# A change to a kernel

A Trainium2 kernel in raw Bass. Each change is traced through the code before it is run; then its result is given, and at the end why.

## The inputs

From the reference program:

~~~python
D_MODEL = 1024
BATCH = 1
SEQ = 512
DEPTH = 1
MIX_WIDTH = D_MODEL
ATT_WIDTH = MIX_WIDTH // 2
ATT_HEAD_DIM = 64
ATT_HEADS = ATT_WIDTH // ATT_HEAD_DIM
ROT_DIM = ATT_HEAD_DIM // 4
ROPE_THETA = 500000.0
MOBA_BLOCK = 256
MOBA_TOPK = 3
Q_CHUNK = 128
MLSTM_WIDTH = MIX_WIDTH - ATT_WIDTH
MLSTM_HEADS = 4
MLSTM_HEAD_DIM = MLSTM_WIDTH // MLSTM_HEADS
MLSTM_CHUNK = 64
CONV_WIDTH = 4
NORM_EPS = 1e-6
IN_SPLITS = (ATT_WIDTH,) * 4 + (MLSTM_WIDTH,) * 5 + (MLSTM_HEADS,) * 2
kernel_name = 'hybrid_moba_mlstm_block'
_drawn_inputs = setup_inputs
def setup_inputs(seed: int = 0) -> dict:
    key = jax.random.key(seed)
    ks = jax.random.split(key, 12)
    f32 = jnp.float32
    nrm = lambda k, shape: jax.random.normal(k, shape, f32)
    in_cols = sum(IN_SPLITS)
    return {
        'x': nrm(ks[0], (BATCH, SEQ, D_MODEL)),
        'pre_norm_g': 1.0 + 0.05 * nrm(ks[1], (DEPTH, D_MODEL)),
        'w_in': nrm(ks[2], (DEPTH, D_MODEL, in_cols)) * D_MODEL ** -0.5,
        'mlstm_i_bias': 0.1 * nrm(ks[3], (DEPTH, MLSTM_HEADS)),
        'mlstm_f_bias': jnp.linspace(3.0, 6.0, MLSTM_HEADS, dtype=f32)[None, :] + 0.01 * nrm(ks[4], (DEPTH, MLSTM_HEADS)),
        'conv_w': nrm(ks[5], (DEPTH, CONV_WIDTH, 2 * MLSTM_WIDTH)) * CONV_WIDTH ** -0.5,
        'conv_b': 0.01 * nrm(ks[6], (DEPTH, 2 * MLSTM_WIDTH)),
        'attn_out_g': 1.0 + 0.05 * nrm(ks[7], (DEPTH, ATT_WIDTH)),
        'mlstm_out_g': 1.0 + 0.05 * nrm(ks[8], (DEPTH, MLSTM_WIDTH)),
        'w_out': nrm(ks[9], (DEPTH, MIX_WIDTH, D_MODEL)) * MIX_WIDTH ** -0.5,
        'post_norm_g': 1.0 + 0.05 * nrm(ks[10], (DEPTH, D_MODEL)),
    }
def setup_inputs(seed=0):
    import zlib
    import numpy as np
    out = dict(_drawn_inputs(seed))
    spreads = {}
    factors = {'mlstm_i_bias': 200.0, 'conv_b': 8.0, 'mlstm_out_g': 12.237, 'attn_out_g': 3.435}
    for name, (base, spread) in spreads.items():
        noise = np.random.default_rng([zlib.crc32(name.encode()), seed]).standard_normal(out[name].shape)
        drawn = base * np.exp(spread * noise) if base else spread * noise
        out[name] = jnp.asarray(drawn.astype(out[name].dtype))
    for name, factor in factors.items():
        out[name] = (out[name] * factor).astype(out[name].dtype)
    return out
~~~

## The kernel

This version passes the check below. Parts that the changes do not touch are left out, as marked.

~~~python
from contextlib import ExitStack
import numpy as np
import concourse.bass as bass
from concourse import mybir
F32 = mybir.dt.float32
F32R = mybir.dt.float32r
ALU = mybir.AluOpType
ACT = mybir.ActivationFunctionType
P = 128
SEQ = 512
D = 1024
NT = SEQ // P
NK = D // P
AW = 512
AH, DH = 8, 64
MH, MD = 4, 128
MV = MD + 2
# ... lines 18 to 39 left out
S_MV, S_MIX, S_AZ, S_AK, S_AQ, S_AV, S_MZ, S_MO, S_OUT = 0, 7, 14, 26, 38, 50, 58, 66, 74
S_Q = (10, 22, 34, 46)
S_QK = S_Q[0]
NSLOT = len(SLOTS)
RAW = 4
RING = 8
AHEAD = 6
X_CHUNKS = ((0, 1), (1, 1), (2, 1), (3, 1), (4, 2), (6, 2))
X_OF = [c for c, (_k, _n) in enumerate(X_CHUNKS) for _ in range(_n)]
X_BEFORE = {0: 0, 1: 1, 2: 2, 3: 3, 4: 4, 5: 5}
WIDE_UNTIL = 4
HALF_SEQ = SEQ // 2
def x_parts(k):
    return k + 2
FIRST_ON_POOL = S_MO
def width(n):
    return MZ_W if S_MZ <= n < S_MZ + NK else AW
def by_blocks(n):
    return S_AK <= n < S_AK + NK or S_AQ <= n < S_AQ + NK
def on_pool(n):
    return n >= FIRST_ON_POOL
R_PRE, R_AG, R_MG, R_CB, R_CW, R_BIAS, R_END = 0, 8, 12, 16, 24, 56, 58
F_X = 0
F_E, F_PM, F_ACC, F_COS, F_SIN, F_U, F_END = 0, 1280, 2304, 3328, 3840, 4352, 5384
F_SM, F_P, F_YA, F_Y = 0, 1024, 2048, 3072
R_MV, R_QK, R_P, R_KT, R_V, R_SIZE = 0, 4160, 6208, 8768, 12864, 16960
R_PT, R_OUT, R_QT = 0, 2048, 4608
P_AT = [0, 512, 896, 1152]
P_END = 1280
NU = NT * AH
UNITS = [("mv", t) for t in range(NT)]
for _h, _g in enumerate(("az", "ak", "aq", "av")):
    UNITS += [("qk", 2 * _h), ("qk", 2 * _h + 1)] + [(_g, t) for t in range(NT)]
UNITS += [(_g, t) for _g in ("mz", "mo") for t in range(NT)]
UNIT_SLOT = {("mv", 3): S_MIX + 3, ("az", 3): S_AZ + 8, ("ak", 3): S_AK + 8, ("av", 3): S_AV + 8, ("aq", 3): S_AQ + 8,
             ("mz", 3): S_MZ + 8, ("mo", 3): S_MO + 8}
UNIT_SLOT.update({("qk", n): S_Q[n // 2] + 2 * (n % 2) + 2 for n in range(2 * MH)})
ST_AT = [S_Q[h] + (10, 8, 8, 8)[h] for h in range(MH)]
PE_ST = {ST_AT[h] + j: (h, j) for h in range(MH) for j in range(NT)}
PE_PV = {ST_AT[h] + NT + t: (h, t) for h in range(MH) for t in range(NT)}
OUT_AT, BACK_AT = (S_AQ + 6, S_AV + 6), (S_AQ + 8, S_AV + 8)
LAST_SLOT = S_MO - 2
# ... lines 82 to 87 stand in the diff
def _event(step, kind, *what):
    EVENTS.setdefault(step, []).append((kind, what))
for _n in range(2):
    _event(_n, "slot", LAST_SLOT + _n)
for _n in range(3):
    _event(_n, "cut", LAST_SLOT + AHEAD + 1 + _n)
for _t in range(NT):
    _event(1 + _t // 2, "mz" if _t >= 2 else "mz_late", _t)
PARTS = {2: 3, 3: 3, 4: 3, 5: 3}
PART_AT = [s for s in range(2, 16) for _ in range(PARTS.get(s, 2))]
OUT_CUTS = {0: 5, 1: 6, 2: 7, 3: 8, 12: 17, 13: 17, 14: 19, 15: 20}
for _n in range(NT):
    for _k in range(NK):
        _at = PART_AT[NK * _n + _k]
        _event(_at, "z_part", _n, _k)
        if _n == NT - 1:
            OUT_CUTS[4 + _k] = _at + 1
    _event(_at + 1, "z", _n)
# ... lines 106 to 112 stand in the diff
    _event(_turn[0], "turn", _n)
def _twos(s):
    return [s + k // 2 for k in range(NK)]
def _apart(s):
    return [s, s, s + 1, s + 1, s + 4, s + 4, s + 5, s + 5]
OUT_ORDER = ((0, 0, _apart(16), 22), (0, 1, _apart(18), 24), (1, 0, _apart(24), 30), (1, 1, _apart(26), 32),
             (2, 0, [32, 32, 33, 33, 34, 34, 35, 35], 36), (2, 1, [35] * 4 + [36] * 4, 37),
             (3, 0, [37] * 4 + [38] * 4, 39), (3, 1, [37] * 4 + [39] * 4, 40))
OUT_OF = {_out[:2]: _n for _n, _out in enumerate(OUT_ORDER)}
for _i, _c, _at, _sum_at in OUT_ORDER:
    if (_i, _c) == (NT - 1, 1):
        for _q in range(2):
            for _k in range(NK):
                _event(_at[_k], "part_q", _q, _k)
            _event(_sum_at + _q, "y_q", _q)
            _event(_sum_at + _q, "y_q_sq", _q)
        continue
    for _k in range(NK):
        _event(_at[_k], "part", _i, _c, _k)
    _event(_sum_at, "y", _i, _c)
    _event(_sum_at, "y_sq", _i, _c)
for _i, (_mean, _end) in enumerate(((25, 26), (33, 34), (38, 38), (41, 41))):
    _event(_mean, "y_fin", _i)
    for _c in range(2):
        _event(_end, "y_end", _i, _c)
for _i in range(NT):
    _s = AH * _i + AH - 1 + LAG_PV
    _late = int(_i < NT - 1)
    _event(_s - 3 + _late, "ya_half", _i)
    _event(_s + 2 * _late, "ya", _i)
    _event(_s + 3 * _late, "ya_sq", _i)
    _event(_s + 1 + 3 * _late, "ya_ms", _i)
    _event(_s + 1 + 4 * _late, "ya_gate", _i)
STEPS = max(EVENTS) + 1
for _s in EVENTS:
    EVENTS[_s].sort(key=lambda e: PRIORITY.index(e[0]))
def _sharers():
    where, last, now = {}, {0: ("mz", 0), 1: ("mz", 1)}, 1
    for s in range(STEPS):
        for kind, what in [e for e in EVENTS.get(s, ()) if e[0] in ("z_part", "part") and e[1][-1] == 0]:
            if kind == "part" and what[0] == NT - 1:
                continue
            user = ("z", what[0]) if kind == "z_part" else ("y", OUT_OF[what[:2]])
            now = 1 - now
            where[user] = (now, last[now])
            last[now] = user
    where["y", OUT_OF[NT - 1, 0]] = (4, ("pt", NU - 2))
    return where
# ... lines 161 to 168 stand in the diff
            return ctx.enter_context(nc.sbuf_tensor(name, shape, dt))
        def sem(name):
            return ctx.enter_context(nc.semaphore(name))
        xT_hi = sb("xT_hi", [P, NK, SEQ], F32R)
        xT_lo = sb("xT_lo", [P, NK, SEQ], F32R)
        w_raw = sb("w_raw", [P, RAW, AW])
        w_hi = sb("w_hi", [P, RING, AW], F32R)
        w_lo = sb("w_lo", [P, RING, AW], F32R)
        farena = sb("farena", [P, F_END])
        rarena = sb("rarena", [P, R_SIZE], F32R)
        silu_az = sb("silu_az", [P, NT, AW])
        gy = sb("gy", [P, 2, NT, AW])
        stage = sb("stage", [P, NT, AW])
        rbc = sb("rbc", [P, SEQ])
        gains = sb("gains", [P, AW])
        ones = nc.const_aps.tensor(1.0, [P, 1], mybir.dt.bfloat16)
        ident = sb("ident", [P, P])
        causal = sb("causal", [P, SEQ])
        causalT = sb("causalT", [P, P])
        rope_sb = sb("rope_sb", [P, NT, 2 * ROT])
        prow = sb("prow", [R_AG, P])
        prow2 = sb("prow2", [P, P])
        pcol = sb("pcol", [P, R_END])
        wide = sb("wide", [P, 2 * AW], F32R)
        aT = sb("aT", [P, NT, 16])
        emt = sb("emt", [P, NT, MH])
        ssx = sb("ssx", [P, NT])
        msx = sb("msx", [P, NT])
        rx = sb("rx", [P, NT])
        rx_half = sb("rx_half", [P, NT])
        rx_fourth = sb("rx_fourth", [P, NT])
        mhalf = sb("mhalf", [P, NT])
        bns = sb("bns", [P, 2, 6])
        mva = sb("mva", [P, 2, 2])
        den = sb("den", [P, 2])
        num = sb("num", [P, 2, MV])
        y2 = num[:, :, 0:P]
        iden = sb("iden", [P, 2])
        vs1 = sb("vs1", [P, 2])
# ... lines 208 to 210 left out
        mx = sb("mx", [P, NU])
        rsum = sb("rsum", [P, NU])
        rrec = sb("rrec", [P, NU])
# ... lines 214 to 220 left out
        bank = [ctx.enter_context(nc.psum_tensor(f"bank{i}", [P, 512], F32)) for i in range(8)]
# ... lines 222 to 233 left out
        decay = [decay_all[:, P_AT[j]:P_AT[j] + SEQ - P * j] for j in range(NT)]
        upad = f_part(F_U, 2, 516)
        cacc = f_part(F_ACC, 2, SEQ)
        pm = f_part(F_PM, 2, SEQ)
        qk_hi = r_part(R_QK, 2, SEQ)
        qk_lo = r_part(R_QK + 2 * SEQ, 2, SEQ)
# ... lines 240 to 249 left out
        rope_t = [f_part(F_COS, SEQ), f_part(F_SIN, SEQ)]
        rope_flat = f_part(F_SIN, P)
        rope_mixed = silu_az[:, 0, 0:P]
        def by_block_order(ap):
            return ap.rearrange("p (m h j) -> p h m j", m=4, h=AH)
        def by_head_order(ap):
            return ap.rearrange("p (h m j) -> p h m j", m=4, h=AH)
        post = stage[:, 0:2].rearrange("p a c -> p (a c)")
        tmp = stage[:, 2:4]
        sm = f_part(F_SM, 2, SEQ)
        prob = f_part(F_P, 2, SEQ)
        ya = f_part(F_YA, 2, AW)
        yb = f_part(F_Y, 2, D)
        quarter = [slice(AW, AW + AW // 2), slice(AW + AW // 2, D)]
        kT_hi = r_part(R_KT, 4, SEQ)
        kT_lo = r_part(R_KT + 4 * SEQ, 4, SEQ)
        v_hl = r_part(R_V, NT * AH, 2 * DH)
        q_hi = r_part(R_QT, 4, SEQ)
        q_lo = r_part(R_QT + 4 * SEQ, 4, SEQ)
        pT = r_part(R_PT, 4, SEQ)
# ... lines 270 to 272 left out
        def out_home(n):
            pairs = r_part(R_OUT, 4, SEQ)
# ... lines 275 to 281 left out
            if n in (12, 14):
                at = (3 - n // 14) * AH
# ... lines 284 to 288 left out
        kq_dram = nc.dram_tensor("kq_rows", (2, AH, DH, SEQ), F32, kind="Internal").ap()
        rope_dram = nc.dram_tensor("rope_rows", (ROT, 2 * SEQ), F32, kind="Internal").ap()
# ... lines 291 to 366 left out
        turn_lo = sem("turn_lo")
# ... lines 368 to 383 left out
        score_ps = sem("score_ps")
        masked = sem("masked")
# ... lines 386 to 392 left out
        ya_summed = sem("ya_summed")
# ... lines 394 to 411 left out
        def projected(eng, *p):
            if p in UNIT_SLOT:
                eng.wait_ge(w_used, UNIT_SLOT[p])
            else:
                eng.wait_ge(proj_ps, sum(1 for q in UNITS[:UNITS.index(p) + 1] if q not in UNIT_SLOT))
# ... lines 417 to 420 left out
        def turn_tile(n):
            _, kind, i = TURNS[n]
# ... lines 423 to 430 left out
        def _(sp):
# ... lines 432 to 445 left out
            for n, (mat, kind, k, c) in enumerate(SLOTS):
# ... lines 447 to 451 left out
                if kind == "cols":
                    src = w[0, k * P:(k + 1) * P, c:c + width(n)]
                    dst = w_raw[:, n % RAW, 0:width(n)]
                else:
                    src = w[0, k * P:(k + 4) * P, c:c + MD].rearrange("(k p) c -> p k c", p=P)
                    dst = w_raw[:, n % RAW, :].rearrange("p (k c) -> p k c", k=4)
                sp.dma_start(dst, src).then_inc(raw_in[n % RAW], 16)
# ... lines 459 to 493 left out
        def _(g):
            def rows_of(p):
                return p.rearrange("o (c p) -> (o c) p", p=P)
            g.memset(ident[:], 0.0).then_inc(cleared, 1)
            g.memset(prow2[:], 0.0).then_inc(par2_clear, 1)
            g.wait_ge(cleared, 1)
            g.affine_select(out=ident[:], in_=ident[:], compare_op=ALU.not_equal, fill=1.0, base=0,
# ... lines 501 to 526 left out
            def rsqrt(dst, src):
                return g.tensor_tensor(dst, src, mhalf[:, 0:src.shape[1]], ALU.pow)
# ... lines 529 to 534 left out
            for j in range(NT):
                g.dma_start(g_dram[:, P_AT[j]:P_AT[j] + SEQ - P * j], rows[4][MH * j:MH * (j + 1), j * P:])\
# ... lines 537 to 570 left out
            g.dma_start(f_part(F_COS, 2 * SEQ), rope_dram.unsqueeze(0).to_broadcast([AH, ROT, 2 * SEQ]))\
# ... lines 572 to 584 left out
            g.affine_select(out=causal[:, SEQ - P:], in_=causal[:, SEQ - P:], compare_op=ALU.is_ge, fill=FAR, base=0,
# ... lines 586 to 599 left out
            def ya_norm(i):
                yv = ya[:, i % 2, :].rearrange("p (h d) -> p h d", h=AH)
                g.wait_ge(rrec_done, i + 1)
                g.wait_ge(ya_summed, 2 * i + 2)
                g.tensor_tensor(yv, yv, rrec[:, AH * i:AH * i + AH].unsqueeze(2).to_broadcast([P, AH, DH]),
                                ALU.mult).then_inc(ya_done, 1)
            for s in range(STEPS):
                for kind, what in EVENTS.get(s, ()):
# ... lines 608 to 610 left out
                    elif kind == "ya" and i < NT - 2:
                        ya_norm(i)
                    elif kind == "ya_ms":
                        g.wait_ge(msa_done, i + 1)
                        rsqrt(ra[:, i:i + 1], msa[:, i:i + 1]).then_inc(ra_done, 1)
                    elif kind == "y_fin":
# ... lines 617 to 643 left out
        def _(a):
# ... lines 645 to 654 left out
            def x_hi_half(q):
# ... lines 656 to 658 left out
                a.activation(xT_hi[:, 0, half], bank[4 + q][:, half], ACT.Copy, scale=pcol[:, R_PRE:R_PRE + 1])\
                    .then_inc(xt_hi, 1)
            def x_hi(k):
                a.wait_ge(xt_ps, x_parts(k))
                a.wait_ge(par_done, 1)
                a.activation(xT_hi[:, k, :], bank[4 + k % 2][:], ACT.Copy, scale=pcol[:, R_PRE + k:R_PRE + k + 1])\
# ... lines 665 to 705 left out
                a.wait_ge(rope_in, 16)
                a.wait_ge(rx_done, 1)
                for t in range(NT):
                    a.activation(rope_mixed[:, t * 2 * ROT:(t + 1) * 2 * ROT].rearrange("p (j q) -> p q j", q=2),
                                 rope_sb[:, t, :].rearrange("p (q j) -> p q j", q=2), ACT.Copy,
                                 scale=rx[:, t:t + 1]).then_inc(rope_scaled, 1)
            def rope_evac():
                a.wait_ge(rope_ps, 1)
                a.activation(rope_flat, bank[6][:, 0:P], ACT.Copy).then_inc(rope_flat_done, 1)
            def conv_silu(n):
                a.wait_ge(conv_done, n + 1)
                a.activation(cacc[:, n % 2, :], cacc[:, n % 2, :], ACT.Silu).then_inc(silu_done, 1)
                a.wait_ge(silu_done, n + 1)
                if n >= 2:
                    a.wait_ge(st_ps, NT * (n // 2))
                a.activation(qk_hi[:, n % 2, :], cacc[:, n % 2, :], ACT.Copy).then_inc(qk_hi_done, 1)
            def pm_high(h, j):
                n = h * NT + j
                w = SEQ - P * j
                a.wait_ge(pm_done, n + 1)
                if h:
                    a.wait_ge(mpv_ps, NT * h)
                a.activation(pm_hi[:, P_AT[j]:P_AT[j] + w], pm[:, n % 2, 0:w], ACT.Copy).then_inc(pm_hi_done, 1)
            def k_high(m):
                a.wait_ge(kq_moved[0], 16 * NT)
                a.activation(kT_hi[:, m, :], whole[:, m, :], ACT.Copy).then_inc(kt_hi, 1)
            def v_copy(t):
                projected(a, "av", t)
                a.wait_ge(kq_out[1], 16 * NT)
                a.activation(stage[:, t, :], bank[t][:], ACT.Copy, scale=rx[:, t:t + 1]).then_inc(v_raw, 1)
            def v_high(t):
                a.wait_ge(v_raw, t + 1)
                a.activation(v_hl[:, t * AH:(t + 1) * AH, 0:DH], stage[:, t, :].rearrange("p (h d) -> p h d", h=AH),
                             ACT.Copy).then_inc(v_hi_done, 1)
            def q_high(m):
                a.wait_ge(kq_moved[1], 16 * NT)
                a.wait_ge(mpv_ps, MH * NT)
                a.activation(q_hi[:, m, :], whole[:, m, :], ACT.Copy).then_inc(qt_hi, 1)
            def turn_high(n):
# ... lines 745 to 751 stand in the diff
                    cut(b + AHEAD - 2)
                    cut(b + AHEAD - 1)
                if b == S_MZ + 1:
                    for t in range(NT):
                        v_copy(t)
                cut(b + AHEAD)
                if b == S_QK:
                    a.wait_ge(onep_done, 1)
                    a.activation(rows[0], rows[2], ACT.Ln).then_inc(ln_done, 1)
                if b == S_QK + 1:
                    rope_scale()
                if b == S_QK + 5:
                    rope_evac()
                if b == S_QK + 3:
                    a.wait_ge(gmax_done, 1)
                    a.wait_ge(gate_clear, 1)
                    a.activation(gate_rows[32:48, :], rows[2], ACT.Copy, scale=-1.0).then_inc(gneg_done, 1)
                if b == ST_AT[0]:
                    a.wait_ge(aT_done, 1)
                    a.activation(emt[:], bank[7][:].rearrange("p (t c) -> p t c", t=NT)[:, :, 32:32 + MH],
                                 ACT.Exp).then_inc(emt_done, 1)
                for h in range(MH):
                    if b - 2 in PE_ST and PE_ST[b - 2][0] == h:
                        pm_high(*PE_ST[b - 2])
                    for c in range(2):
                        if b == S_Q[h] + 2 * c + 5:
                            conv_silu(2 * h + c)
                        if b == ST_AT[h] + c:
                            decays(h, 2 * c)
                            decays(h, 2 * c + 1)
                for c in range(2):
                    for t in (2 * c, 2 * c + 1):
                        if b == S_AK - 3 + c:
                            az_evac(a, t)
                        if b == S_MZ + 1 + c:
                            v_high(t)
                if S_AQ + 5 <= b < S_AQ + 5 + NT:
                    k_high(b - S_AQ - 5)
                if S_MZ + 5 <= b < S_MZ + 7:
                    q_high(2 * (b - S_MZ - 5))
                    q_high(2 * (b - S_MZ - 5) + 1)
            def out_cut(n):
# ... lines 794 to 797 left out
                elif m in (3, 15):
                    a.wait_ge(score_ps, AH)
                elif m == 12:
                    a.wait_ge(pv_ps, AH)
                elif m == 13:
                    a.wait_ge(score_ps, 2 * AH)
                elif m == 14:
                    a.wait_ge(pv_ps, 2 * AH)
# ... lines 806 to 808 left out
            squares = {"ya": 0, "y": 0}
            def junk_free():
                a.wait_ge(ym_gained, NT)
                for kind, done in (("ya", ssa_done), ("y", ssy_done)):
                    if squares[kind]:
                        a.wait_ge(done, squares[kind])
            def exp_of(s):
                n = (unit(s)[0] + 1) * P
                a.wait_ge(masked, s + 1)
# ... lines 818 to 821 left out
            def pt_high(u):
                n = (unit(u)[0] + 1) * P
# ... lines 824 to 827 left out
            for s in range(STEPS):
                events = EVENTS.get(s, ())
                for kind, what in events:
                    if kind == "mz":
                        mz_evac(a, *what)
                    elif kind == "z":
                        z_evac(a, *what)
                for kind, what in events:
                    if kind == "turn":
                        turn_high(*what)
                    elif kind == "cut" and what[0] < S_OUT:
                        cut(*what)
                if LAG_T <= s < NU + LAG_T:
                    pt_high(s - LAG_T)
                if s < NU:
# ... lines 843 to 846 left out
                for kind, what in events:
                    i = what[0]
                    if kind == "ya_sq":
                        a.wait_ge(ya_done, i + 1)
                        junk_free()
                        squares["ya"] += 1
                        a.activation(gains[:], ya[:, i % 2, :], ACT.Square,
                                     accum_out=ssa[:, i:i + 1]).then_inc(ssa_done, 1)
                    elif kind == "y_sq":
# ... lines 856 to 862 left out
                    elif kind == "y_q_sq":
# ... lines 864 to 870 left out
                    elif kind == "cut" and i >= S_OUT:
# ... lines 872 to 875 left out
        def _(v):
# ... lines 877 to 881 left out
            def f32(ap):
                return ap.bitcast(F32)
# ... lines 884 to 901 left out
            def x_low(k):
                v.wait_ge(xt_hi, x_parts(k))
                v.scalar_tensor_tensor(out=xT_lo[:, k, :], in0=bank[4 + k % 2][:],
                                       scalar=pcol[:, R_PRE + k:R_PRE + k + 1], in1=f32(xT_hi[:, k, :]), op0=ALU.mult,
                                       op1=ALU.subtract).then_inc(xt_lo, 1)
            def x_low_half(q):
                half = slice(q * HALF_SEQ, (q + 1) * HALF_SEQ)
                v.wait_ge(xt_hi, q + 1)
                v.scalar_tensor_tensor(out=xT_lo[:, 0, half], in0=bank[4 + q][:, half], scalar=pcol[:, R_PRE:R_PRE + 1],
                                       in1=f32(xT_hi[:, 0, half]), op0=ALU.mult, op1=ALU.subtract).then_inc(xt_lo, 1)
# ... lines 912 to 962 left out
            def conv_in(n):
# ... lines 964 to 968 left out
                v.tensor_tensor(u[:, KCONV - 1:KCONV - 1 + SEQ], bank[4 + n % 2][:], rbc[:], ALU.mult).then_inc(u_done, 1)
            def conv(n):
# ... lines 971 to 977 left out
                link(v.tensor_scalar(acc, u[:, 0:SEQ], tap[0], pcol[:, R_CB + c:R_CB + c + 1], ALU.mult, ALU.add))
                for j in range(1, KCONV):
                    ins = v.scalar_tensor_tensor(out=acc, in0=u[:, j:j + SEQ], scalar=tap[j], in1=acc, op0=ALU.mult,
# ... lines 981 to 989 left out
            def weighted(h, j):
                n = h * NT + j
                w = SEQ - P * j
# ... lines 993 to 998 left out
            def pm_low(h, j):
                n = h * NT + j
                w = SEQ - P * j
                v.wait_ge(pm_hi_done, n + 1)
                part = (slice(None), slice(P_AT[j], P_AT[j] + w))
                v.tensor_tensor(pm_lo[part], pm[:, n % 2, 0:w], f32(pm_hi[part]), ALU.subtract).then_inc(pm_lo_done, 1)
# ... lines 1005 to 1059 left out
            def v_low(t):
                part = v_hl[:, t * AH:(t + 1) * AH]
                v.wait_ge(v_hi_done, t + 1)
                v.tensor_tensor(part[:, :, DH:], stage[:, t, :].rearrange("p (h d) -> p h d", h=AH),
                                f32(part[:, :, 0:DH]), ALU.subtract).then_inc(v_lo_done, 1)
# ... lines 1065 to 1075 left out
                        if b == S_Q[h] + 2 * c + 6:
                            qk_low(2 * h + c)
                if b - 3 in PE_ST:
                    pm_low(*PE_ST[b - 3])
                if b < LAST_SLOT and b - 3 in PE_PV and PE_PV[b - 3][1] % 2 == 1:
                    head_norm(2 * PE_PV[b - 3][0] + PE_PV[b - 3][1] // 2)
                if b - 2 in PE_PV:
                    head_sum(*PE_PV[b - 2])
                if b == S_MZ + 5:
                    q_low(0)
                    q_low(1)
                cut(b + AHEAD)
                if b == S_QK:
                    gate_low()
                if b == S_QK + 1:
                    gate_sums()
                if b == S_QK + 2:
                    gate_maxima()
                if b == S_QK + 6:
                    v.wait_ge(gcol_ps, 1)
                    v.tensor_copy(aT[:], bank[7][:].rearrange("p (t c) -> p t c", t=NT)[:, :, 0:16])\
                        .then_inc(aT_done, 1)
                for c in range(2):
                    for m in (2 * c, 2 * c + 1):
                        if b == S_AQ - 3 + (m > 0):
                            kq_rows(0, m)
                        if b == S_AV - 3 + (m > 0):
                            kq_rows(1, m)
                        if b == S_MZ + 2 + c:
                            v_low(m)
                if S_AQ + 6 <= b < S_AQ + 6 + NT:
                    k_low(b - S_AQ - 6)
                if b - 2 in PE_PV and PE_PV[b - 2][1] % 2 == 1 and b < LAST_SLOT - 1:
                    head_stats(2 * PE_PV[b - 2][0] + PE_PV[b - 2][1] // 2)
                for h in range(MH):
                    for c in range(2):
                        if b == S_Q[h] + 2 * c + 3:
                            conv_in(2 * h + c)
                            conv(2 * h + c)
            def turn(n):
# ... lines 1116 to 1122 stand in the diff
                v.scalar_tensor_tensor(out=gate[:, t, :], in0=gate[:, t, :], scalar=1.0, in1=bank[t][:], op0=ALU.add,
                                       op1=ALU.mult).then_inc(mz_gated, 1)
            def z_gate(n):
                t = NT - 1 - n
                v.wait_ge(z_done, n + 1)
                v.wait_ge(gate_done, n + 1)
                v.scalar_tensor_tensor(out=ym[:, t, :], in0=tmp[:, n % 2, :], scalar=1.0, in1=gate[:, t, :], op0=ALU.add,
                                       op1=ALU.mult).then_inc(ym_gated, 1)
            def ya_half(i, q):
                if i < NT - 1:
                    v.wait_ge(yt_ps, AH * i + 4 * q + 4)
                else:
                    v.wait_ge(pv_ps, AH * i + 4 * q + 4)
                if i >= 2:
                    v.wait_ge(ssa_done, i - 1)
                    v.wait_ge(ya_gated, i - 1)
                v.tensor_reduce(ya[:, i % 2, :].rearrange("p (h d) -> p h d", h=AH)[:, 4 * q:4 * q + 4, :],
                                bank[3 if i < NT - 1 else 2 + q][:].rearrange("p (h a d) -> p h d a", h=4, a=2), mybir.AxisListType.X,
                                ALU.add).then_inc(ya_summed, 1)
            def y2_sum(u):
                v.wait_ge(pv_ps, u + 2)
                if u:
                    v.wait_ge(yt_ps, u)
                v.tensor_reduce(y2, bank[2][:].rearrange("p (u a q) -> p u q a", u=2, a=2), mybir.AxisListType.X,
# ... lines 1147 to 1153 stand in the diff
                    v.wait_ge(causal_done, 1)
                at = score_at(s)
                v.tensor_tensor_reduce(sm[:, s % 2, 0:n], bank[6 + s % 2][:, at:at + n], causal[:, SEQ - n:], -Q_SCALE,
                                       BIG, ALU.add, ALU.min, mx[:, s:s + 1]).then_inc(masked, 1)
            def pt_low(u):
                n = (unit(u)[0] + 1) * P
                v.wait_ge(pt_hi, u + 1)
                v.tensor_tensor(pT[:, 2 * (u % 2) + 1, 0:n], bank[4 + u % 2][:, 0:n], f32(pT[:, 2 * (u % 2), 0:n]),
                                ALU.subtract).then_inc(pt_lo, 1)
            def ya_whole(i):
                if i == NT - 1:
                    v.wait_ge(prob_done, NU)
                    v.reciprocal(rrec[:, AH * i:AH * i + AH], rsum[:, AH * i:AH * i + AH]).then_inc(rrec_done, 1)
                ya_half(i, 1)
                if i < NT - 1:
                    v.reciprocal(rrec[:, AH * i:AH * i + AH], rsum[:, AH * i:AH * i + AH]).then_inc(rrec_done, 1)
                if i < NT - 2:
                    return
                v.wait_ge(rrec_done, i + 1)
                v.wait_ge(ya_summed, 2 * i + 2)
                yv = ya[:, i % 2, :].rearrange("p (h d) -> p h d", h=AH)
                v.tensor_tensor(yv, yv, rrec[:, AH * i:AH * i + AH].unsqueeze(2).to_broadcast([P, AH, DH]),
                                ALU.mult).then_inc(ya_done, 1)
            def ya_scale(i):
                v.wait_ge(ssa_done, i + 1)
                v.tensor_scalar(msa[:, i:i + 1], ssa[:, i:i + 1], 1.0 / AW, EPS, ALU.mult, ALU.add).then_inc(msa_done, 1)
            def ya_gate(i):
                t = NT - 1 - i
                v.wait_ge(ya_done, i + 1)
                v.wait_ge(ra_done, i + 1)
                v.wait_ge(az_gained, NT)
                v.scalar_tensor_tensor(out=silu_az[:, t, :], in0=ya[:, i % 2, :], scalar=ra[:, i:i + 1],
                                       in1=silu_az[:, t, :], op0=ALU.mult, op1=ALU.mult).then_inc(ya_gated, 1)
            def y_gain(i, c):
                n, cols = OUT_OF[i, c], slice(c * AW, (c + 1) * AW)
                v.wait_ge(ssy_done, n + 1)
                v.wait_ge(post_in, 16)
                if i >= 2:
                    v.wait_ge(out_ready, 2 * (i - 1))
# ... lines 1193 to 1227 left out
            for s in range(STEPS):
                events = EVENTS.get(s, ())
                if s < NU:
# ... lines 1231 to 1240 left out
                for kind, what in events:
                    if kind == "mz":
                        mz_gate(*what)
                    elif kind == "z":
                        z_gate(*what)
                if LAG_T <= s < NU + LAG_T:
# ... lines 1247 to 1252 left out
                for kind, what in events:
                    if kind == "ya_half":
                        ya_half(*what, 0)
                    elif kind == "ya":
                        ya_whole(*what)
                    elif kind == "ya_ms":
                        ya_scale(*what)
                    elif kind == "ya_gate":
                        ya_gate(*what)
                    elif kind == "y":
                        y_gain(*what)
                    elif kind == "y_q":
                        y_quarter(*what)
                    elif kind == "y_fin" and what[0] < NT - 1:
                        y_mean(*what)
                    elif kind == "y_end":
                        y_out(*what)
        @block.tensor
        def _(pe):
# ... lines 1272 to 1275 left out
            def x_part(k, t):
                cols = slice(t * P, (t + 1) * P)
                return xT_hi[:, k, cols], xT_lo[:, k, cols]
# ... lines 1279 to 1287 left out
            pe.transpose(bank[6][:, 0:R_AG], prow[:], ident[0:R_AG, 0:R_AG]).then_inc(par_ps, 1)
            def turn_x_half(q):
                pe.wait_ge(x_in[0], 16)
                for t in (2 * q, 2 * q + 1):
                    mm = pe.transpose(bank[4 + q][:, t * P:(t + 1) * P], x_sb[:, t, 0:P], ident[:])
                mm.then_inc(xt_ps, 1)
            def turn_x(k):
                pe.wait_ge(x_in[X_OF[k]], 16)
                pe.wait_ge(xt_lo, max(2, x_parts(k - 2)))
                for t in range(NT):
                    mm = pe.transpose(bank[4 + k % 2][:, t * P:(t + 1) * P], x_sb[:, t, k * P:(k + 1) * P], ident[:])
                mm.then_inc(xt_ps, 1)
            def by_slot(n, k, nk, part, free):
                low_done(pe, n)
                for t in range(NT):
                    if k == 0:
                        free(t)
                    mm = product(bank[t][:, 0:width(n)], *part(k, t), *w_part(n, slice(0, width(n))), k == 0,
                                 k == nk - 1)
                    if k == nk - 1 and t < NT - 1:
                        mm.then_inc(proj_ps, 1)
                mm.then_inc(w_used, 1)
            def mv_terms(k, term, tiles=range(NT)):
                (x_hi, x_lo), (wk_hi, wk_lo) = (xT_hi, xT_lo), w_part(k)
                xs, ws = ((x_hi, wk_hi), (x_lo, wk_hi), (x_hi, wk_lo))[term]
                for t in tiles:
                    mm = pe.matmul(bank[t][:], xs[:, k, t * P:(t + 1) * P], ws, start=k + term == 0, stop=False)
                return mm
# ... lines 1316 to 1339 left out
            def mix_slot(c):
                low_done(pe, S_MIX + c)
                pe.wait_ge(xt_lo, x_parts(4 * c + 3))
                for kk in range(4):
                    k = 4 * c + kk
                    mm = product(bank[7][:], *w_part(S_MIX + c, slice(kk * P, (kk + 1) * P)), xT_hi[:, k, :],
                                 xT_lo[:, k, :], k == 0, k == NK - 1)
                mm.then_inc(w_used, 1)
            def parameter_cols():
                pe.wait_ge(par2_in, 96)
                pe.wait_ge(par_done, 1)
                pe.transpose(bank[6][:, 0:P], prow2[:], ident[:]).then_inc(par2_ps, 1)
            def rx_rows():
                pe.wait_ge(rx_done, 1)
                pe.wait_ge(xt_lo, x_parts(NK - 1))
                for t in range(NT):
                    mm = pe.transpose(bank[5][:, t * P:(t + 1) * P], rx[:, t:t + 1].to_broadcast([P, P]), ident[:])
                mm.then_inc(rbc_ps, 1)
            def rope_rows():
                pe.wait_ge(par_done, 2)
                pe.wait_ge(rope_scaled, NT)
                pe.transpose(bank[6][:, 0:P], rope_mixed, ident[:]).then_inc(rope_ps, 1)
            def gate_cols():
# ... lines 1363 to 1365 left out
                for t in range(NT):
                    mm = pe.transpose(bank[7][:, t * P:(t + 1) * P], stage[:, 0, t * P:(t + 1) * P], ident[:])
                mm.then_inc(gcol_ps, 1)
            def head_scores(h, j):
# ... lines 1370 to 1377 left out
                src = slice(j * P, (j + 1) * P)
                product(bank[6][:, 0:SEQ - j * P], qk_hi[:, 1, src], qk_lo[:, 1, src],
                        qk_hi[:, 0, j * P:], qk_lo[:, 0, j * P:], True, True).then_inc(st_ps, 1)
            def head_values(h, t):
# ... lines 1382 to 1390 left out
                for j in range(t + 1):
                    w = slice(P_AT[j] + (t - j) * P, P_AT[j] + (t - j + 1) * P)
                    pe.matmul(o[:, 0:2 * MV], pm_hi[:, w], mv[:, j * MH + h, :], start=j == 0, stop=False)
                    mm = pe.matmul(o[:, 0:MV], pm_lo[:, w], mv[:, j * MH + h, 0:MV], start=False, stop=j == t)
                mm.then_inc(mpv_ps, 1)
# ... lines 1396 to 1409 left out
            def qk_slot(b, n, first):
                low_done(pe, b)
                if first:
                    if n == 0:
                        pe.wait_ge(xt_lo, x_parts(NK - 1))
                    elif n == 1:
# ... lines 1416 to 1418 left out
                for kk in range(4):
                    k = 4 * (not first) + kk
                    mm = product(bank[4 + n % 2][:], *w_part(b, slice(kk * P, (kk + 1) * P)), xT_hi[:, k, :],
                                 xT_lo[:, k, :], k == 0, k == NK - 1)
                mm.then_inc(w_used, 1)
            def by_block(n, k, free):
                low_done(pe, n)
                for m in range(4):
                    if k == 0:
                        free(m)
                    mm = product(bank[m][:], *w_part(n, slice(m * P, (m + 1) * P)), xT_hi[:, k, :], xT_lo[:, k, :],
                                 k == 0, k == NK - 1)
                    if k == NK - 1 and m < 3:
                        mm.then_inc(proj_ps, 1)
                mm.then_inc(w_used, 1)
            def mz_mixed(t):
                pe.wait_ge(v_raw, t + 1)
                pe.transpose(bank[t][:, MZ_W:], mix_rows[0:MIX_W, t * P:(t + 1) * P], ident[0:MIX_W, 0:MIX_W])
            def mz_slot(b):
                by_slot(b, b - S_MZ, NK, x_part, mz_mixed)
            for b in range(S_QK, LAST_SLOT):
                if b < S_MZ and (b - S_QK) % 12 < 4:
                    n = 2 * ((b - S_QK) // 12) + (b - S_QK) % 12 // 2
                    qk_slot(b, n, b % 2 == 0)
                elif b < S_AK:
                    by_slot(b, b - S_AZ, NK, x_part, lambda t: pe.wait_ge(mv_lo_done, t + 1))
                elif b < S_AQ:
                    by_block(b, b - S_AK, lambda m: pe.wait_ge(az_done, m + 1))
                elif b < S_AV:
                    by_block(b, b - S_AQ, lambda m: pe.wait_ge(kq_ready, m + 1))
                elif b < S_MZ:
                    by_slot(b, b - S_AV, NK, x_part, lambda t: pe.wait_ge(kq_ready, NT + t + 1))
                else:
                    mz_slot(b)
                if b == S_QK + 3:
                    rope_rows()
                if b == S_QK + 5:
                    gate_cols()
                mlstm(b)
            def shared_free(kind, n):
                before, m = SHARED[kind, n][1]
                pe.wait_ge({"mz": mz_gated, "z": z_done, "y": y_done, "pt": pt_lo}[before], m + 1)
            def z_part(n, k):
                t, slot = NT - 1 - n, S_MO + k
                if n == 0:
                    low_done(pe, slot)
                if k == 0:
                    shared_free("z", n)
                mm = product(shared("z", n)[:], *x_part(k, t), *w_part(slot), k == 0, k == NK - 1)
                if n == NT - 1:
                    mm.then_inc(w_used, 1)
                elif k == NK - 1:
                    mm.then_inc(proj_ps, 1)
            def turn(n):
# ... lines 1473 to 1482 stand in the diff
            def out_part(i, c, k):
                n, slot = OUT_OF[i, c], S_OUT + NK * c + k
                turned(i, k)
                low_done(pe, slot)
                if k == 0:
                    shared_free("y", n)
                mm = product(blocks(shared("y", n)[:]), *x_part(k, NT - 1 - i), *out_home(slot - S_OUT), k == 0,
                             k == NK - 1)
                if k == NK - 1:
                    mm.then_inc(oa_ps, 1)
            def out_quarter(q, k):
                slot = S_OUT + NK + k
                turned(NT - 1, k)
                low_done(pe, slot)
                if k == 0 and q == 0:
                    pe.wait_ge(pt_lo, NU)
                elif k == 0:
                    pe.wait_ge(masked, NU)
                hi, lo = out_home(slot - S_OUT)
                mm = product(blocks(bank[(5, 7)[q]][:])[:, 0:2], *x_part(k, 0), hi[:, 2 * q:2 * q + 2],
                             lo[:, 2 * q:2 * q + 2], k == 0, k == NK - 1)
                if k == NK - 1:
                    mm.then_inc(oaq_ps, 1)
            def pair_scores(s):
                t, h = unit(s)
                n = (t + 1) * P
                pe.wait_ge(qt_lo, h // 2 + 1 if s < AH else 4)
                pe.wait_ge(kt_lo, 4)
# ... lines 1511 to 1518 stand in the diff
                    for q, half in enumerate(rows_of):
                        lhs = (q_lo if step == 2 else q_hi)[half, h // 2, t * P:(t + 1) * P]
                        keys_of = kT_lo if step == 1 else kT_hi
                        mm = pe.matmul(bank[6 + q][:, at:at + n], lhs, keys_of[half, h // 2, 0:n], start=step == 0,
                                       stop=step == 2)
                        if step == 2:
                            mm.then_inc(score_ps, 1)
            def turn_y2(u):
                h = u % AH
# ... lines 1528 to 1533 stand in the diff
                if u == 0:
                    pe.wait_ge(mz_gated, NT)
                elif u % 2 == 0:
                    pe.wait_ge(y2_done, u)
                for j in range(t + 1):
                    mm = pe.matmul(bank[2][:, 2 * P * (u % 2):2 * P * (u % 2 + 1)], v_hl[:, j * AH + h, :],
                                   pT[:, 2 * (u % 2):2 * (u % 2) + 2, j * P:(j + 1) * P], start=j == 0, stop=j == t)
                mm.then_inc(pv_ps, 1)
            def tile_values(u):
                h = u % AH
                if h == 0:
                    pe.wait_ge(y2_done, N_WIDE)
                elif h == 4:
                    pe.wait_ge(ya_summed, 2 * (NT - 1))
                for q in range(2):
                    mm = pe.matmul(bank[2 + h // 4][:, h % 4 * P:(h % 4 + 1) * P], pT[:, 2 * (u % 2) + q, 0:P],
                                   v_hl[:, h, :], start=q == 0, stop=q == 1)
                mm.then_inc(pv_ps, 1)
            for s in range(STEPS):
# ... lines 1553 to 1561 stand in the diff
                u = s - LAG_T
                if 0 <= u < NU:
                    t, h = unit(u)
                    pe.wait_ge(prob_done, u + 1)
                    if u >= 2:
                        pe.wait_ge(pt_lo, u - 1)
                    else:
                        pe.wait_ge(u_done, 2 * MH)
                    for j in range(t + 1):
                        mm = pe.transpose(bank[4 + u % 2][:, j * P:(j + 1) * P], prob[:, u % 2, j * P:(j + 1) * P],
                                          ident[:])
                    mm.then_inc(pt_ps, 1)
                if 0 <= s - LAG_YT < N_WIDE and s % 2 == 0:
                    turn_y2(s - LAG_YT)
                    turn_y2(s - LAG_YT + 1)
                for kind, what in events:
                    if kind == "slot":
                        mz_slot(*what)
                    elif kind == "z_part":
                        z_part(*what)
                    elif kind == "part":
                        out_part(*what)
                    elif kind == "part_q":
                        out_quarter(*what)
                u = s - LAG_PV
                if 0 <= u < NU:
                    pe.wait_ge(pt_lo, u + 1)
                    pe.wait_ge(v_lo_done, NT)
                    if u < N_WIDE:
                        wide_values(u)
                    else:
                        tile_values(u)
_INS = ["x", "pre_norm_g", "w_in", "mlstm_i_bias", "mlstm_f_bias", "conv_w", "conv_b", "attn_out_g", "mlstm_out_g",
        "w_out", "post_norm_g"]
def rope_table():
    inv = np.power(np.float32(500000.0), -np.arange(HALF, dtype=np.float32) * np.float32(2.0) / np.float32(ROT))
    ang = np.arange(SEQ, dtype=np.float32)[:, None] * inv.astype(np.float32)[None, :]
    cos, sin = np.cos(ang), np.sin(ang)
    return np.concatenate([cos, cos, -sin, sin], axis=1).astype(np.float32)
def kernel(**inputs):
# ... lines 1602 to 1607 left out
    args.append(nc.dram_tensor("out_y", (1, SEQ, D), F32, kind="ExternalOutput").ap())
# ... lines 1609 to 1611 left out
~~~

## The check

Each version is built for the chip and then run in the instruction-level simulator with its race detector on. The run must end, and the outputs must be finite and agree with the reference within bounds. A version can fail by a data race, a semaphore race, a deadlock, NaN or inf, wrong values, a read of memory that it has not written, or a refusal by the build. The simulator fills memory that was never written with NaN and refuses most reads of bytes that still belong to an earlier tile. The race detector takes semaphore waits and drains, with what follows from them, as order. Queue order serves between TensorE's matmuls and transposes, except in the row-tile case below; on another engine it does not order a compute instruction's write after an earlier compute instruction's read, whatever the distance. It also counts as data races, when nothing orders them, two engines on one PSUM bank and 32-partition quadrant, reads included; two matmuls from different row tiles of one tiling mode into one bank and quadrant; and two Pool instructions in which different Q7 cores both read or both write the same 16 partitions, the cores being counted from each operand's start partition. A wait on an engine's compute instruction covers its earlier compute instructions. Most reads of SBUF or PSUM bytes last written under another tensor's name are refused, padding included.

## Change 1, to the kernel above

~~~diff
--- before.py
+++ after.py
@@ -82,6 +82,7 @@
 LAG_T, LAG_PV, LAG_FOLD, LAG_YT = 2, 3, 5, 6
 N_WIDE = AH * (NT - 1)
 FOURS_FROM = AH * (NT - 2)
+EIGHT_FROM = AH * (NT - 1)
 EVENTS = {}
 PRIORITY = ("mz", "mz_late", "z", "slot", "z_part", "part", "part_q", "ya_half", "ya", "ya_sq", "ya_ms",
             "ya_gate", "y_sq", "y", "y_q_sq", "y_q", "y_fin", "y_end", "cut", "turn")
@@ -106,7 +107,7 @@
 for _n in sorted(OUT_CUTS):
     _event(OUT_CUTS[_n], "cut", S_OUT + _n)
 TURNS = sorted([((9, 11, 15, 23)[_n], "ym", _n) for _n in range(NT)] + [
-    (19, "ya", 0), (27, "ya", 1), (33, "ya", 2), (37, "ya", 3)])
+    (19, "ya", 0), (25, "ya", 1), (33, "ya", 2), (37, "ya", 3)])
 TURN_BANK = 6
 TURN_OF = {_turn[1:]: _n for _n, _turn in enumerate(TURNS)}
 for _n, _turn in enumerate(TURNS):
@@ -161,8 +162,14 @@
 SHARED = _sharers()
 def unit(u):
     return NT - 1 - u // AH, u % AH
+def score_group(s):
+    return s - s % (2 if s < FOURS_FROM else 4 if s < EIGHT_FROM else 8)
 def score_at(s):
-    return SEQ // 2 * (s % 4 // 2) if s >= FOURS_FROM else 0
+    return (unit(s)[0] + 1) * P * ((s - score_group(s)) // 2)
+def scores_ready(s):
+    return s + 1 if s < FOURS_FROM else score_group(s) + (4 if s < EIGHT_FROM else 8)
+def turn_bank(n):
+    return 3 if EIGHT_FROM <= TURNS[n][0] < NU else TURN_BANK
 def build(nc, x, pre_g, w_in, i_bias, f_bias, conv_w, conv_b, attn_g, mlstm_g, w_out, post_g, rope, out):
     with ExitStack() as ctx:
         def sb(name, shape, dt=F32):
@@ -745,7 +752,7 @@
                 k, t = turn_tile(n)
                 a.wait_ge(turn_ps, n + 1)
                 projected(a, "mo", NT - 1 - t)
-                a.activation(xT_hi[:, k:k + 4, t * P:(t + 1) * P], bank[TURN_BANK][:].rearrange("p (k c) -> p k c", k=4),
+                a.activation(xT_hi[:, k:k + 4, t * P:(t + 1) * P], bank[turn_bank(n)][:].rearrange("p (k c) -> p k c", k=4),
                              ACT.Copy).then_inc(turn_hi, 1)
             for b in range(S_QK, LAST_SLOT + 1):
                 if b == S_QK:
@@ -1116,7 +1123,7 @@
                 k, t = turn_tile(n)
                 part = (slice(None), slice(k, k + 4), slice(t * P, (t + 1) * P))
                 v.wait_ge(turn_hi, n + 1)
-                v.tensor_tensor(xT_lo[part], bank[TURN_BANK][:].rearrange("p (k c) -> p k c", k=4), f32(xT_hi[part]),
+                v.tensor_tensor(xT_lo[part], bank[turn_bank(n)][:].rearrange("p (k c) -> p k c", k=4), f32(xT_hi[part]),
                                 ALU.subtract).then_inc(turn_lo, 1)
             def mz_gate(t):
                 v.wait_ge(mz_done, t + 1)
@@ -1147,7 +1154,7 @@
                                 ALU.add).then_inc(y2_done, 2)
             def mask(s):
                 n = (unit(s)[0] + 1) * P
-                v.wait_ge(score_ps, s + 1 if s < FOURS_FROM else s // 4 * 4 + 4)
+                v.wait_ge(score_ps, scores_ready(s))
                 if s >= 2:
                     v.wait_ge(prob_done, s - 1)
                 if s == 0:
@@ -1473,10 +1480,13 @@
                 _, kind, i = TURNS[n]
                 t = NT - 1 - i
                 pe.wait_ge(ym_gated if kind == "ym" else ya_gated, i + 1)
-                pe.wait_ge(masked, min(TURNS[n][0], NU))
+                if turn_bank(n) == TURN_BANK:
+                    pe.wait_ge(masked, min(TURNS[n][0], NU))
+                else:
+                    pe.wait_ge(ya_summed, (TURNS[n][0] - LAG_YT) // 4 + 1)
                 src = ym[:, t] if kind == "ym" else silu_az[:, t]
                 for k in range(4):
-                    mm = pe.transpose(bank[TURN_BANK][:, k * P:(k + 1) * P], src[:, k * P:(k + 1) * P], ident[:])
+                    mm = pe.transpose(bank[turn_bank(n)][:, k * P:(k + 1) * P], src[:, k * P:(k + 1) * P], ident[:])
                 mm.then_inc(turn_ps, 1)
             def turned(i, k):
                 pe.wait_ge(turn_lo, TURN_OF["ym" if k < 4 else "ya", i] + 1)
@@ -1511,8 +1521,8 @@
                 if s < 2:
                     pe.wait_ge(num_done, MH * NT)
                 else:
-                    pe.wait_ge(masked, s if s < FOURS_FROM else s // 4 * 4)
-                    pe.wait_ge(turn_lo, sum(1 for turn_at in TURNS if turn_at[0] < s))
+                    pe.wait_ge(masked, score_group(s))
+                    pe.wait_ge(turn_lo, sum(1 for turn_at in TURNS if turn_at[0] < score_group(s)))
                 rows_of = [slice(0, DH), slice(DH, 2 * DH)]
                 at = score_at(s)
                 for step in range(3):
@@ -1528,6 +1538,9 @@
                 pe.wait_ge(y2_done, u + 1)
                 if h % 4 == 0 and u:
                     pe.wait_ge(ya_summed, u // 4)
+                for n in range(len(TURNS)):
+                    if turn_bank(n) != TURN_BANK and 0 <= u + LAG_YT - TURNS[n][0] < 2:
+                        pe.wait_ge(turn_lo, n + 1)
                 pe.transpose(bank[3][:, h % 4 * P:(h % 4 + 1) * P], y2[:, u % 2, :], ident[:]).then_inc(yt_ps, 1)
             def wide_values(u):
                 t, h = unit(u)
@@ -1553,9 +1566,12 @@
                 events = EVENTS.get(s, ())
                 if s < FOURS_FROM and s % 2 == 0:
                     pair_scores(s)
-                elif s < NU and s % 4 == 0:
+                elif s < EIGHT_FROM and s % 4 == 0:
                     pair_scores(s)
                     pair_scores(s + 2)
+                elif s == EIGHT_FROM:
+                    for first in range(s, NU, 2):
+                        pair_scores(first)
                 for kind, what in events:
                     if kind == "turn":
                         turn(*what)
~~~

### Trace

1. The diff, hunk by hunk.
 - `EIGHT_FROM = AH * (NT - 1)` is a new constant.
 - `TURNS`: the ("ya", 1) turn moves from step 27 to step 25.
 - New helpers `score_group`, `scores_ready` and `turn_bank`; `score_at` is recomputed. They touch columns of banks 6 and 7, and bank 3.
 - Scalar `turn_high` and vector `turn` read `bank[turn_bank(n)]`, signalling `turn_hi` and `turn_lo`.
 - Vector `mask` waits on `score_ps` through `scores_ready`.
 - PE `turn` waits on `masked` for bank 6 or on `ya_summed` for bank 3, and writes the chosen bank.
 - `pair_scores` waits on `masked` and `turn_lo` by group.
 - `turn_y2` gains a wait on `turn_lo`.
 - The PE step loop issues four `pair_scores` calls at step 24.

2. Constants. NT = 4 and AH = 8 give NU = 32, N_WIDE = 24, FOURS_FROM = 16 and EIGHT_FROM = 24. LAG_T is 2, LAG_PV is 3 and LAG_YT is 6. `unit(u)` gives tile 3 for u 0..7 down to tile 0 for u 24..31.

3. `TURNS` sorted: 0 (9, ym0), 1 (11, ym1), 2 (15, ym2), 3 (19, ya0), 4 (23, ym3), 5 (25, ya1), 6 (33, ya2), 7 (37, ya3). `EIGHT_FROM <= TURNS[n][0] < NU` holds only for n = 5, so turn 5 alone uses bank 3. The order of kinds is as before, so `TURN_OF` keeps its numbering.

4. Score placement. For s below 16 the group is the pair and the column is 0. For s = 16 and 18, tile 1 gives columns 0 and 256, each 256 wide. For s = 24, 26, 28, 30, tile 0 gives columns 0, 128, 256, 384, each 128 wide, ending at 512. Does one bank receive different row tiles? Bank 6 always takes rows 0..63 and bank 7 rows 64..127, so no. Does a later `start` damage a finished group? The Trainium skill's PSUM page says `first_mm` clears bits and not data, and each group of three is complete in its bank before the next one starts there. This closes.

5. Score counts. Each `pair_scores` adds 2 to `score_ps`. Step 24 makes four calls, reaching 32, and `scores_ready(24..31)` is 24 + 8 = 32. For s = 16 it is 20, matching two calls at step 16. `mask(0)` waits for 1. The counts agree.

6. Reuse of banks 6 and 7 at step 24: `pe.wait_ge(masked, score_group(s))` is 24, so all earlier scores have been read. `turn_lo` must reach the number of turns before step 24, which is 5 (steps 9, 11, 15, 19, 23). Turn 4 at step 23 needs `masked` at 23, meaning s = 22, the last score in bank 6, has been read. All of these are issued before step 24. Turns 6 and 7 in bank 6 wait for `masked` at 32. Nothing open here.

7. Entry of turn 5 into bank 3. `pe.wait_ge(ya_summed, (TURNS[n][0] - LAG_YT) // 4 + 1)` is 19 // 4 + 1 = 5. `ya_half` adds one per half, so 5 means i = 2, q = 0 has been read, covering u = 16..19. That half waits for `yt_ps` at 8·2 + 4 = 20, which needs `turn_y2(19)` to have finished. The rewrite of bank 3 is thereby ordered after its reader. `ya_gated` at 2 comes from the `ya_gate` event of i = 1 at step 18 + 4 = 22, which is earlier.

8. The exit from bank 3: the new lines in `turn_y2` are `if turn_bank(n) != TURN_BANK and 0 <= u + LAG_YT - TURNS[n][0] < 2:` followed by `pe.wait_ge(turn_lo, n + 1)`. With n = 5 the difference is u + 6 − 25. It is −1 for u = 18, 0 for u = 19, 1 for u = 20 and 2 for u = 21. The wait for `turn_lo` at 6 is therefore emitted for u = 19 and u = 20.

9. On which steps do those units run? `if 0 <= s - LAG_YT < N_WIDE and s % 2 == 0:` calls `turn_y2(s - LAG_YT)` and `turn_y2(s - LAG_YT + 1)`.
 - Step 6 runs u = 0, 1, with no bank 3 turn in range.
 - Step 24 runs u = 18, 19.
 - Step 26 runs u = 20, 21.
 - Step 28 runs u = 22, 23, the last pair.

 So u = 20 waits after turn 5 has been issued at step 25, as needed. But u = 19 is issued in step 24, a full step before `turn(5)`.

10. Could anything else raise `turn_lo` to 6 before then? Its printed increment is in vector `turn(n)`, after `v.wait_ge(turn_hi, n + 1)`. Scalar `turn_high(n)` waits on `turn_ps` at n + 1. `turn_ps` rises by one at the end of each PE `turn(n)`. By step 24 the PE has issued turns 0..4, giving `turn_ps` = 5 and `turn_lo` at most 5. The sixth increment needs transposes that stand later in the PE's own instruction stream, behind the blocked wait.

11. Could the transposes be pulled ahead? The Trainium skill's TensorE page allows only LDWEIGHTS to be pulled ahead of in-flight matmuls; the matmuls stay in program order. A transpose is a matmul in that account, so turn 5 cannot overtake the wait in `turn_y2(19)`. A second cycle confirms it: turn 5 also needs `ya_summed` at 5, which needs `yt_ps` at 20, which needs `turn_y2(19)`.

12. Other users of bank 3: `tile_values` at h = 4 waits for `ya_summed` at 6, and follows `turn_y2(20)` and its wait. No race shows there, and execution would not reach it.

13. Forecast: the score grouping and bank 3's data order hold. The wait emitted for u = 19 makes the PE wait at step 24 for a turn it issues at step 25. This is certain on every schedule, so the version is expected to hang.

Verdict before the run: it deadlocks (chance of passing: 2 in 100).

### Result

The version deadlocked.

~~~text
DeadlockException: Deadlock detected!
simulate(): machine quiescent with 13 timeline(s) still parked — deadlock:
  Core 0: DVE waits for PE, PE waits for DVE.
  Core 0: DVE is stuck at I-2289 (EventSemaphore, just before kernel.py:1146): yt_ps (Sem211) is 19 and must be >= 20. PE I-4324 (Matmult, kernel.py:1544) would add 1, but PE is stuck at it; 4 more instructions would add to it.
  Core 0: PE is stuck at I-4324 (Matmult, kernel.py:1544): turn_lo (Sem184) is 5 and must be >= 6. DVE I-2301 (TensorTensor, kernel.py:1126) would add 1, but comes 9 instructions after I-2289, where DVE is stuck; 2 more instructions would add to it.
  Core 0: PL is stuck at I-496 (TensorTensor, kernel.py:535): msy_done (Sem224) is 0 and must be >= 1. DVE I-2
~~~

## Trying a fix

Steps 8 to 11 found this fault. The PE's `turn_lo` at 5, needing 6, is the wait emitted in `turn_y2(19)`, ahead of `turn(5)`; the DVE's `yt_ps` at 19, needing 20, is that transpose's missing increment. A repair must measure from the pair's issue step.

~~~diff
--- before.py
+++ after.py
@@ -1540,5 +1540,5 @@
                     pe.wait_ge(ya_summed, u // 4)
                 for n in range(len(TURNS)):
-                    if turn_bank(n) != TURN_BANK and 0 <= u + LAG_YT - TURNS[n][0] < 2:
+                    if turn_bank(n) != TURN_BANK and 0 <= u - u % 2 + LAG_YT - TURNS[n][0] < 2:
                         pe.wait_ge(turn_lo, n + 1)
                 pe.transpose(bank[3][:, h % 4 * P:(h % 4 + 1) * P], y2[:, u % 2, :], ident[:]).then_inc(yt_ps, 1)
~~~

The even base of the pair gives -1 for u = 18 and 19, and 1 for u = 20 and 21, so `turn_lo` at 6 is awaited only at step 26, after `turn(5)` at step 25. The first rewrite of bank 3, at u = 20, still follows both readers, and `yt_ps` reaches 20 for `ya_half(2, 0)`. No count or space changes. The remaining risk is an ordering in left-out lines, hidden by the hang; a pass is likely. Chance of passing: 91 in 100.

The patched version passed the check.

The run confirms that the cycle is gone and that the counts and bank 3's order satisfy the checker; the patched version was not run on a chip. The patch cures the fault and gives up nothing of the change. "must measure from the pair's issue step" is too strong: one wait at u = 20 would serve. "awaited only at step 26" holds within `turn_y2`; `turned(1, k)` for k from 4 awaits the same count from step 28 on.

## Why change 1 failed

The rule that decides is that an engine cannot pass a wait whose increment depends on an instruction later in its own stream. It follows from the code and the message. Before the change every turn used `TURN_BANK`, so `turn_y2` shared no bank with a turn and needed no wait on `turn_lo`.

The Trainium skill's TensorE page keeps matmuls in program order, and its hang page names unsatisfiable semaphore waits, so a chip would hang too (not run).

The trace in hindsight. The forecast was right, and by the true cause. Step 9 decided it; steps 10 and 11 closed the cycle.

Step 7 is false in "at step 18 + 4 = 22": the event is `_s + 1 + 4 * _late` = 18 + 1 + 4 = 23. That is still before step 25, so nothing else changes.

The pass of the patched version bears out the score grouping and bank 3's data order of steps 4 to 8 as far as the checker goes. No second fault showed.

To carry over. When a wait is placed by a window of step numbers, list the step at which each waiting unit is really issued, and check that the wait does not stand ahead of an instruction of the same engine on which its increment depends. Units issued in pairs or larger groups can put it there.
